# A change to a kernel

A Trainium2 kernel in raw Bass. Each change is traced through the code before it is run; then its result is given, and at the end why.

## The inputs

From the reference program:

~~~python
D_MODEL = 1024
BATCH = 1
SEQ = 256
DEPTH = 2
MIX_WIDTH = D_MODEL
GROUP_WIDTH = MIX_WIDTH // 4
HEAD_DIM = 64
H_A = GROUP_WIDTH // HEAD_DIM
H_IDX = 4
D_IDX = 64
TOPK_MAX = 256
H_B = GROUP_WIDTH // HEAD_DIM
MLA_Q_RANK = 256
MLA_KV_RANK = 128
MLA_NOPE = 64
MLA_ROPE = 32
MLA_V = 64
ROPE_THETA = 10000.0
H_C = GROUP_WIDTH // HEAD_DIM
S5_GROUP_CH = 16
S5_GROUPS = GROUP_WIDTH // S5_GROUP_CH
S5_STATE = 64
REL_BUCKETS = 32
REL_MAX_DIST = 128
PEER_HEADS = 8
PEER_KEYS = 128
PEER_N = PEER_KEYS * PEER_KEYS
PEER_DKEY = 256
PEER_TOPK = 16
PEER_CHUNK = 128
Q_BLOCK = 128
EPS = 1e-6
IN_SIZES = (H_A * HEAD_DIM, H_A * HEAD_DIM, H_A * HEAD_DIM,
            H_IDX * D_IDX, D_IDX, H_IDX,
            MLA_Q_RANK, MLA_KV_RANK, MLA_ROPE,
            H_C * HEAD_DIM, H_C * HEAD_DIM, H_C * HEAD_DIM, H_C,
            GROUP_WIDTH)
IN_WIDTH = sum(IN_SIZES)
kernel_name = "hybrid_dsa_mla_fox_s5_peer_block"
~~~

The reference program's inputs, by name, type and shape:

~~~text
x: float32 [1, 256, 1024]
c: float32 [1, 1024]
positions: int32 [1, 256]
rel_bias: float32 [32, 4]
ada_w: float32 [2, 1024, 6144]
ada_b: float32 [2, 6144]
norm1_g: float32 [2, 1024]
w_in: float32 [2, 1024, 2536]
mla_q_norm_g: float32 [2, 256]
mla_kv_norm_g: float32 [2, 128]
mla_w_uq: float32 [2, 256, 384]
mla_w_ukv: float32 [2, 128, 512]
fox_b_f: float32 [2, 4]
s5_A_re: float32 [2, 16, 64]
s5_A_im: float32 [2, 16, 64]
s5_log_dt: float32 [2, 16]
s5_B_re: float32 [2, 16, 64, 16]
s5_B_im: float32 [2, 16, 64, 16]
s5_C_re: float32 [2, 16, 16, 64]
s5_C_im: float32 [2, 16, 16, 64]
s5_D: float32 [2, 256]
s5_w_glu: float32 [2, 256, 256]
s5_b_glu: float32 [2, 256]
group_norm_g: float32 [2, 1024]
w_out: float32 [2, 1024, 1024]
norm2_g: float32 [2, 1024]
peer_w_q: float32 [2, 1024, 2048]
peer_subkeys1: float32 [2, 128, 128]
peer_subkeys2: float32 [2, 128, 128]
peer_u: float32 [2, 16384, 1024]
peer_v: float32 [2, 16384, 1024]
final_g: float32 [1024]
~~~

## The kernel

This version passes the check below. Parts that the changes do not touch are left out, as marked.

~~~python
from contextlib import ExitStack
import numpy as np
import concourse.bass as bass
from concourse import mybir
F32 = mybir.dt.float32
F32R = mybir.dt.float32r
I32 = mybir.dt.int32
U32 = mybir.dt.uint32
ALU = mybir.AluOpType
ACT = mybir.ActivationFunctionType
AX_X = mybir.AxisListType.X
P = 128
DEPTH = 2
D = 1024
KT = D // P
T = 256
TT = T // P
# ... lines 18 to 21 left out
NOPE = 64
ROPE = 32
EPS = 1e-6
TOPK = 64
BUCKETS = 32
# ... lines 27 to 40 left out
PERM = [0, 2, 1, 3]
MIX_BLOCKS = ["du0", "du1", "aq0", "B0", "ik", "iq0", "B1", "iq1", "fq0", "fk0", "fk1", "fq1", "fv0", "fv1",
              "ckv", "cq0", "aq1", "cq1", "ak0", "av0", "av1", "ak1", "kr", "UQ", "UKV"]
ADA = 6 * KT
PQ = 2 * PH
MIX = len(MIX_BLOCKS) + KT
LAYER_BLOCKS = MIX + PQ + 2 * KEYS
N_MAIN = ADA + DEPTH * LAYER_BLOCKS
N_BLOCKS = N_MAIN + (DEPTH - 1) * ADA
# ... lines 50 to 55 left out
QUADS = T // 4
# ... lines 57 to 75 left out
def columns(sizes):
    at, out = 0, {}
    for name, n in sizes:
        out[name] = (at, at + n)
        at += n
    return out, at
CONST_AT, N_CONST = columns([("ident", P), ("ones", P), ("iota", P),
                             ("freq", 3), ("phase", 3), ("mul", 3), ("thr", BUCKETS - 1), ("neghalf", TT)])
MIXC_AT, N_MIXC = columns([("utri", TT * T), ("causal", P + T), ("time", T)])
SMALL_AT, N_SMALL = columns([("n1g", KT), ("n2g", KT), ("adab", ADA), ("qg", 2), ("kvg", 1), ("gng", KT), ("lre", NS5),
                             ("lim", NS5), ("ldt", NS5), ("D", 2), ("bglu", 2), ("iwcf", KT * 8), ("bf", HEADS),
                             ("sk1", P), ("sk2", P)])
VEC_AT, N_VEC = columns([("c", KT), ("fg", KT), ("rel", BUCKETS * HEADS)])
# ... lines 89 to 95 left out
def constants():
    k = np.zeros((P, N_CONST), np.float32)
    km = np.zeros((P, N_MIXC), np.float32)
    def put(name, v):
        a, at = (k, CONST_AT) if name in CONST_AT else (km, MIXC_AT)
        a[:, at[name][0]:at[name][1]] = v
# ... lines 102 to 108 left out
    put("iota", p[None, :])
# ... lines 110 to 113 left out
    scale = (NOPE + ROPE) ** -0.5
# ... lines 115 to 117 left out
    put("mul", np.stack([np.where(p < NOPE + ROPE, scale, scale * sign), np.ones(P), sign], axis=1))
# ... lines 119 to 124 left out
def build(nc, stream, s5w, consts, mixc, small, vec, pos, x_in, out):
    with ExitStack() as ctx:
        def sb(name, shape, dt=F32):
            return ctx.enter_context(nc.sbuf_tensor(name, shape, dt))
        def sem(name):
            return ctx.enter_context(nc.semaphore(name))
        base = (nc.sbuf_base + 31) // 32 * 32
        ctx.enter_context(nc.sbuf_tensor("slab", [P, 20480], F32))
        def at_byte(name, at, shape, dt=F32):
            return nc.alloc_sbuf_tensor_at(name, [P] + shape, dt, offset=base + at, align_bytes=32)
        KB = 1024
        ring = at_byte("ring", 0, [RING, BLOCK])
        split_hi = at_byte("split_hi", 16 * KB, [SPLIT, BLOCK], F32R)
        split_lo = at_byte("split_lo", 32 * KB, [SPLIT, BLOCK], F32R)
        tables = at_byte("tables", 16 * KB, [HEADS * (P + T) + 3 * T])
        KM = at_byte("KM", 26 * KB, [N_MIXC])
        s5raw = at_byte("s5raw", 32 * KB, [1024])
        hT = at_byte("hT", 48 * KB, [KT, T])
        h_hi = at_byte("h_hi", 48 * KB, [KT, T], F32R)
        w_hi = at_byte("w_hi", 72 * KB, [SPLIT, T], F32R)
        w_lo = at_byte("w_lo", 76 * KB, [SPLIT, T], F32R)
# ... lines 146 to 154 stand in the diff
        ynT = at_byte("ynT", 72 * KB, [KT, T])
        t5 = tables[:, 0:HEADS * (P + T)].rearrange("p (q s) -> p q s", q=HEADS)
        rope = tables[:, HEADS * (P + T):].rearrange("p (r t) -> p r t", r=3)
        xT = sb("xT", [P, KT, T])
        grid = sb("grid", [P, KEYS * T])
        K = sb("K", [P, N_CONST])
        S = sb("S", [P, DEPTH, N_SMALL])
        V = sb("V", [P, N_VEC])
        mod2 = sb("mod2", [P, DEPTH, ADA])
        tiny = sb("tiny", [P, 217])
        g3 = grid[:, :].rearrange("p (a t) -> p a t", a=KEYS)
        def g(at, *shape):
            n = int(np.prod(shape))
            v = grid[:, at:at + n]
            if len(shape) == 2:
                v = v.rearrange("p (a b) -> p a b", a=shape[0])
            if len(shape) == 3:
                v = v.rearrange("p (a b c) -> p a b c", a=shape[0], b=shape[1])
            return v
        du = g(0, 2, T)
# ... lines 175 to 215 left out
        nlogf = at_byte("nlogf", 64 * KB, [TT, HEADS, P])
# ... lines 217 to 233 left out
        sc1 = tn(KT)
        sc2 = tn(KT)
        dt5, lr5, th5, mag5, phi5, phh5, phl5, ta5, tb5, tc5, cre5, cim5 = [tn(NS5) for _ in range(12)]
        zf = tn(TT * HEADS)
        mnf = tn(TT * HEADS)
        azf = tn(TT * HEADS)
        lf = tn(TT * HEADS)
        logf = tn(TT * HEADS)
        cumf = tn(TT * HEADS)
        nmx = tn(2 * HEADS)
        sums = tn(2 * HEADS)
        rs = tn(2 * HEADS)
        yss = tn(2)
        yrs = tn(2)
        v8 = tn(8)
        posc = tn(2)
        epst = tn(1)
        junk = tn(1)
        zero = tn(1)
        drel = at_byte("drel", 70 * KB + 512, [(BUCKETS - 1) * HEADS])
# ... lines 254 to 259 stand in the diff
        idxf = at_byte("idxf", 75 * KB, [PH, 2, PK])
        icf = at_byte("icf", 76 * KB, [2, PH, PK])
        icu = at_byte("icu", 77 * KB, [PH, PK], U32)
        icu2 = at_byte("icu2", 77 * KB + 512, [PH, PK], U32)
        gsum = tn(PH)
        posi = grid[:, 4096:4096 + T + TT].bitcast(I32)
        posf = g(0, T)
        ang = g(512, 3, T)
        kk = g(1536, 3, T)
        kw = g(2560, 3, T)
        dist = g(29440, P + T)
        FIRST = BUCKETS - 1 - 4 * (ADA // KT)
        ge = at_byte("ge", 32 * KB, [FIRST, P + T], F32R)
        diag = at_byte("diag", 48 * KB, [2, HEADS, 2, P], F32R)
        ACC0 = 8192
        def const(name):
            if name in MIXC_AT:
                return KM[:, MIXC_AT[name][0]:MIXC_AT[name][1]]
# ... lines 278 to 283 stand in the diff
        bank = ctx.enter_context(nc.psum_tensor("bank", [P, 8, 512], F32))
        def region(p):
            return bank[:, p % 2, 0:T]
        def pair(w):
            return bank[:, 2 + 2 * w:4 + 2 * w, :].rearrange("p b c -> p (b c)")
        def turned(w):
            return pair(w).rearrange("p (q j t) -> p q j t", q=HEADS, j=TT)
        const_in, small_in, vec_in, pos_in, x_loaded = (sem(n) for n in ("const_in", "small_in", "vec_in", "pos_in", "x_loaded"))
        slot_filled = [sem(f"slot_filled{i}") for i in range(RING)]
        block_used = sem("block_used")
        s5w_in = sem("s5w_in")
        silu_ready = sem("silu_ready")
        region_filled, act_taken, dve_taken = sem("region_filled"), sem("act_taken"), sem("dve_taken")
        sq_ready, xr_ready, h_ready = sem("sq_ready"), sem("xr_ready"), sem("h_ready")
        rope_arg, rope_sin, rope_ready = sem("rope_arg"), sem("rope_sin"), sem("rope_ready")
        s5_exp, s5_lr, s5_mag, trig_arg, trig_ready, trig_arg2 = (sem(n) for n in ("s5_exp", "s5_lr", "s5_mag", "trig_arg", "trig_ready", "trig_arg2"))
        scanned, im_ready = sem("scanned"), sem("im_ready")
        bu_ready, bu_taken, re_ready = sem("bu_ready"), sem("bu_taken"), sem("re_ready")
        g5_ready, sq5_ready, s5_out = sem("g5_ready"), sem("sq5_ready"), sem("s5_out")
        sqB_ready, latent_ready = sem("sqB_ready"), sem("latent_ready")
        f_abs, f_exp, f_log, logf_ready, cb_ready, mc_ready = (sem(n) for n in ("f_abs", "f_exp", "f_log", "logf_ready", "cb_ready", "mc_ready"))
        dots_ready, relu_ready = sem("dots_ready"), sem("relu_ready")
        logits_ready, logits_taken, max_ready, probs_ready = (sem(n) for n in ("logits_ready", "logits_taken", "max_ready", "probs_ready"))
        pt_ready, pt_taken, pv_done, pv_taken = sem("pt_ready"), sem("pt_taken"), sem("pv_done"), sem("pv_taken")
        yss_ready, yrs_ready, yn_ready = sem("yss_ready"), sem("yrs_ready"), sem("yn_ready")
        kr_ready = sem("kr_ready")
        gate_max, gate_exp, picked, pick_ready = sem("gate_max"), sem("gate_exp"), sem("picked"), sem("pick_ready")
# ... lines 311 to 316 stand in the diff
        dist_ready, ge_ready, diag_ready, bucket_added, t5_ready = (sem(n) for n in ("dist_ready", "ge_ready", "diag_ready", "bucket_added", "t5_ready"))
        hotA, hotB = [[hots[:, j, part, :, :] for j in range(2)] for part in range(2)]
        spilled, mixc_in, tables_in = (sem(n) for n in ("spilled", "mixc_in", "tables_in"))
        ada_used, ada_columns = (sem(n) for n in ("ada_used", "ada_columns"))
        ada_filled = [sem(f"ada_filled{i}") for i in range(2)]
        hi_ready, lo_ready, late_lo, h_split = sem("hi_ready"), sem("lo_ready"), sem("late_lo"), sem("h_split")
        vhi_ready, v_ready, v_used = sem("vhi_ready"), sem("v_ready"), sem("v_used")
        turned_picks = sem("turned_picks")
        spill = nc.dram_tensor("spill", (P, HEADS * (P + T) + 3 * T), F32).ap()
        block = ctx.enter_context(nc.Block())
        def mix_at(l):
            return ADA + l * LAYER_BLOCKS
        def early_at(l):
            return mix_at(l) + MIX
        @block.sync
        def _(sp):
            sp.dma_start(V[:, :], vec).then_inc(vec_in, 16)
            for s in range(RING):
                sp.dma_start(ring[:, s, :], stream[s]).then_inc(slot_filled[s], 16)
                if s == 1:
                    sp.dma_start(K[:, :], consts).then_inc(const_in, 16)
                    sp.dma_start(posi, pos).then_inc(pos_in, 16)
                    sp.dma_start(S[:, :, :], small).then_inc(small_in, 16)
# ... lines 340 to 353 left out
            for l in range(DEPTH):
# ... lines 355 to 358 left out
                if l + 1 == DEPTH:
# ... lines 360 to 368 left out
                            sp.wait_ge(ada_used, i * 8 + (ADA + k - 1))
                            sp.dma_start(ada_ring[:, k % 2, :], stream[bass.ds(i * 8 + (N_MAIN + l * ADA + k), 1)]
                                         .rearrange("o p c -> (o p) c")).then_inc(ada_filled[k % 2], 16)
                segment(late + RING + 120, LATE - 120, v_ready, l * KEYS + SPLIT + 120)
            sp.wait_ge(out_ready, 1)
            sp.dma_start(out, hT[:, :, :]).then_inc(out_stored, 16)
            sp.wait_ge(out_stored, 16)
        @block.gpsimd
        def _(pool):
            gp = nc.gpsimd
            for l in range(DEPTH):
                for n in range(6):
                    pool.wait_ge(yss_ready, 6 * l + n + 1)
                    gp.tensor_tensor(yrs[:, n % 2:n % 2 + 1], yss[:, n % 2:n % 2 + 1], const("neghalf")[:, 0:1],
                                     ALU.pow).then_inc(yrs_ready, 1)
                e0 = early_at(l)
                def low(i, j):
                    pool.wait_ge(hi_ready, i * SPLIT + (l * EARLY + j + 1))
                    gp.tensor_tensor(split_lo[:, j, :], ring[:, (e0 + j) % RING, :], split_hi[:, j, :].bitcast(F32), ALU.subtract)\
                        .then_inc(lo_ready, 1)
# ... lines 389 to 394 stand in the diff
            t = take(l, f"yt{n}")
            for k in range(2):
                last = nc.scalar.activation(ynT[:, kt0 + k, i * P:i * P + P], t[:, k * P:k * P + P], ACT.Copy,
                                            scale=small_of(l, "gng")[:, kt0 + k:kt0 + k + 1])
            last.then_inc(act_taken, 1)
        @block.scalar
        def _(act):
            steps = [0]
            def link(ins):
                steps[0] += 1
                ins.then_inc(act_step, 1)
                act.wait_ge(act_step, steps[0])
            def take(l, name):
                p = l * N_REG + REG_POS[name]
                act.wait_ge(region_filled, p + 1)
                return region(p)
            def copy(l, name, dst, scale=1.0):
                return nc.scalar.activation(dst, take(l, name)[:, 0:dst.free_size()], ACT.Copy, scale=scale)\
                    .then_inc(act_taken, 1)
            def root(l, name, n, dst):
                nc.scalar.activation(dst, take(l, name), ACT.Sqrt, bias=epst[:, 0:1], scale=1.0 / n).then_inc(act_taken, 1)
# ... lines 416 to 422 left out
            nc.scalar.activation(siluc[:, :], V[:, VEC_AT["c"][0]:VEC_AT["c"][1]], ACT.Sigmoid).then_inc(silu_ready, 1)
            act.wait_ge(dist_ready, 1)
            act.wait_ge(const_in, 16)
            def diagonals(b, j):
                for q in range(HEADS):
                    for part, d in enumerate((drel_hi[:, :].bitcast(F32), drel_lo)):
                        last = nc.scalar.activation(diag[:, j, q, part, :], ident, ACT.Copy, scale=d[:, bass.ds(b * HEADS + PERM[q], 1)])
# ... lines 430 to 441 left out
            for q in range(HEADS):
                at = VEC_AT["rel"][0] + PERM[q]
                nc.scalar.activation(t5[:, q, :], bank[:, 2 + q, 0:P + T], ACT.Identity, bias=V[:, at:at + 1]).then_inc(t5_ready, 1)
            for l in range(DEPTH):
# ... lines 446 to 457 left out
                for k in range(KT):
                    act.wait_ge(xr_ready, 2 * KT * l + k + 1)
                    nc.scalar.activation(hT[:, k, :], sq[:, k, :], ACT.Identity, bias=mod2[:, l, k:k + 1],
                                         scale=sc1[:, k:k + 1]).then_inc(h_ready, 1)
                def rows(name, dst, i):
                    nc.scalar.activation(dst[:, :, i * P:i * P + P], take(l, name).rearrange("p (a b) -> p a b", a=TT),
                                         ACT.Copy).then_inc(act_taken, 1)
                def relu(i):
                    w = (i + 1) * P
                    act.wait_ge(dots_ready, TT * l + i + 1)
                    nc.scalar.activation(soft[:, i, :, 0:w], pair(i).rearrange("p (q s) -> p q s", q=HEADS)[:, :, 0:w],
                                         ACT.Relu).then_inc(relu_ready, 1)
                def exponents(n):
                    w = (n % 2 + 1) * P
                    act.wait_ge(max_ready, 6 * l + n + 1)
                    for q in range(HEADS):
                        h = PERM[q]
                        last = nc.scalar.activation(soft[:, n % 2, q, 0:w], soft[:, n % 2, q, 0:w], ACT.Exp,
                                                    bias=nmx[:, 4 * (n % 2) + q:4 * (n % 2) + q + 1],
# ... lines 477 to 486 left out
                nc.scalar.activation(sinT, phase, ACT.Sin, scale=TWOPI).then_inc(trig_ready, 1)
                copy(l, "du1", du[:, 1, :])
                act.wait_ge(trig_arg2, l + 1)
                nc.scalar.activation(cosT, tmp, ACT.Sin, scale=-TWOPI).then_inc(trig_ready, 1)
# ... lines 491 to 500 left out
                nc.scalar.activation(lf, azf, ACT.Exp, scale=-1.0).then_inc(f_exp, 1)
                act.wait_ge(f_exp, l + 1)
                nc.scalar.activation(lf, lf, ACT.Ln, bias=1.0).then_inc(f_log, 1)
# ... lines 504 to 547 left out
                for i in range(2):
                    nc.scalar.activation(sg5[:, i, :], take(l, f"glu{i}"), ACT.Sigmoid, bias=small_of(l, "bglu")[:, i:i + 1])\
# ... lines 550 to 572 left out
                for k in range(KT):
                    act.wait_ge(xr_ready, 2 * KT * l + KT + k + 1)
                    for dst in (h_hi, h_full):
                        last = nc.scalar.activation(dst[:, k, :], sq[:, k, :], ACT.Identity,
                                                    bias=mod2[:, l, 3 * KT + k:3 * KT + k + 1], scale=sc2[:, k:k + 1])
# ... lines 578 to 586 left out
                            copy(l, f"sc{h - 1}_{i}", scores[:, i * PH + h - 1, :])
                first = KEYS // 2 * l
                def gelu_pair(i, j):
                    act.wait_ge(a_ready, i * 4 + (first + j + 1))
                    for w in range(2):
                        high(PQ + 2 * j + w + SPLIT, i, 8)
                    nc.scalar.activation(grid[:, bass.ds(i * (8 * T) + j * 2 * T, 2 * T)], bank[:, j, :],
                                         ACT.Gelu_apprx_tanh).then_inc(gelu_done, 1)
                def gelus(i):
                    for j in range(4):
                        gelu_pair(i, j)
                with act.Fori(0, 6, 1) as i:
                    gelus(i)
                for i in range(TT):
                    act.wait_ge(gate_max, TT * l + i + 1)
                    nc.scalar.activation(vc[:, i, :, :], vc[:, i, :, :], ACT.Exp).then_inc(gate_exp, 1)
                gelus(6)
                def column_hots(q):
                    for t in range(4):
                        at = 4 * q + t
# ... lines 607 to 619 stand in the diff
                        for q in range(2):
                            column_hots(q)
                    gelu_pair(7, j)
                def weights_high():
                    act.wait_ge(w_ready, QUADS * (l + 1))
                    for j in range(SPLIT):
                        nc.scalar.activation(w_hi[:, j, :], grid[:, j * T:j * T + T], ACT.Copy).then_inc(vhi_ready, 1)
                for p in range(LATE_PAIRS):
                    a0 = FIRST_LATE + 2 * p
                    n = 8 * (p + 1)
                    for q in (2 * p, 2 * p + 1):
                        if q + 2 < QUADS:
                            act.wait_ge(g_ready, QUADS * l + q + 1)
                            column_hots(q + 2)
                    if p == LATE_PAIRS - 1:
                        weights_high()
                    act.wait_ge(a_ready, first + FIRST_LATE // 2 + p + 1)
                    for w in range(2):
                        high(PQ + a0 + w + SPLIT)
                    both = bank[:, p % 4, :].rearrange("p (b t) -> p b t", b=2)
# ... lines 640 to 656 left out
                for c in range(2):
                    nc.scalar.activation(y_rows[:, 1, c * 512:c * 512 + 512], bank[:, 6 + c, :], ACT.Copy).then_inc(y_copied, 1)
            squares(x_done, DEPTH - 1)
            act.wait_ge(region_filled, DEPTH * N_REG + 1)
            nc.scalar.activation(rstd, bank[:, 0, 0:T], ACT.Sqrt, bias=epst[:, 0:1], scale=1.0 / D).then_inc(act_taken, 1)
        @block.vector
        def _(dve):
# ... lines 664 to 675 left out
            v.tensor_tensor(siluc, siluc, V[:, VEC_AT["c"][0]:VEC_AT["c"][1]], ALU.mult).then_inc(silu_ready, 1)
# ... lines 677 to 680 left out
            r0 = VEC_AT["rel"][0]
            dve.wait_ge(vec_in, 16)
            link(v.tensor_tensor(drel[:, :], V[:, r0 + HEADS:r0 + BUCKETS * HEADS], V[:, r0:r0 + (BUCKETS - 1) * HEADS], ALU.subtract))
            v.tensor_scalar(dist[:, 0:P], posf[:, 0:P], posc[:, 0:1], -1.0, ALU.subtract, ALU.mult)
            v.tensor_scalar(dist[:, P:P + T], posf, posc[:, 1:2], -1.0, ALU.subtract, ALU.mult)
            link(v.tensor_copy(drel_hi[:, :], drel[:, :]))
            v.tensor_tensor(drel_lo[:, :], drel[:, :], drel_hi[:, :].bitcast(F32), ALU.subtract).then_inc(dist_ready, 1)
# ... lines 688 to 707 left out
            def add_biases(l, b):
                dve.wait_ge(ada_columns, ADA // KT * (l + 1))
                link(v.tensor_tensor(mod2[:, l, :], bank[:, b, 0:ADA], small_of(l, "adab"), ALU.add))
# ... lines 711 to 732 left out
            for l in range(DEPTH):
# ... lines 734 to 749 left out
                link(v.tensor_tensor(tb5, ta5, phi5, ALU.subtract))
                link(v.tensor_tensor(phh5, ta5, tb5, ALU.subtract))
                link(v.tensor_tensor(phl5, phi5, phh5, ALU.subtract))
# ... lines 753 to 758 left out
                link(v.tensor_tensor(phase, phase, tmp, ALU.subtract))
# ... lines 760 to 762 left out
                v.tensor_tensor(phase, phase, tmp, ALU.subtract).then_inc(trig_arg, 1)
                dve.wait_ge(trig_arg, l + 1)
                link(v.tensor_scalar(tmp, phase, 0.25, None, ALU.add))
                v.scalar_tensor_tensor(tmp, tmp, 0.5, tmp, ALU.is_gt, ALU.subtract).then_inc(trig_arg2, 1)
                c3 = cosT.rearrange("p (j t) -> p j t", j=NS5)
                s3 = sinT.rearrange("p (j t) -> p j t", j=NS5)
                def turned_real(m):
                    dve.wait_ge(bu_ready, 2 * l + m + 1)
                    s = slice(1024 * m, 1024 * m + 1024)
# ... lines 772 to 774 left out
                def turned_imaginary(m):
                    s = slice(1024 * m, 1024 * m + 1024)
# ... lines 777 to 779 left out
                    link(v.tensor_tensor(vim[:, s], vim[:, s], rot, ALU.subtract))
# ... lines 781 to 787 left out
                def coefficients():
# ... lines 789 to 797 left out
                    link(v.tensor_tensor(cim5, cim5, phi5, ALU.subtract))
# ... lines 799 to 810 left out
                    link(v.tensor_tensor(csre, csre, s5t, ALU.subtract))
                    v.tensor_tensor(csim, cre, cib, ALU.mult)
                    link(v.tensor_tensor(s5t, cim, crb, ALU.mult))
                    link(v.scalar_tensor_tensor(csim, csim, -1.0, s5t, ALU.mult, ALU.subtract))
                def scan(k):
                    for j in (2 * k, 2 * k + 1):
                        s = slice(T * j, T * j + T)
# ... lines 818 to 827 left out
                def scored(i):
                    w = (i + 1) * P
                    at = 0 if i == 0 else P
# ... lines 831 to 836 left out
                    link(v.tensor_tensor(work[:, 0:w], score[:, 0:w], causal[:, at:at + w], ALU.add))
                    best(i, 4)
                def masked(i):
                    w = (i + 1) * P
                    at = 0 if i == 0 else P
                    best(i, TOPK // 8 - 4)
                    link(v.tensor_scalar(work[:, 0:w], work[:, 0:w], TAKEN / 2, -BIG, ALU.is_ge, ALU.mult))
                    link(v.tensor_tensor(work[:, 0:w], work[:, 0:w], causal[:, at:at + w], ALU.add))
# ... lines 845 to 848 left out
                    link(v.tensor_tensor(mA[:, :, at:at + w], t5[:, :, at:at + w],
                                         work[:, 0:w].unsqueeze(1).broadcast_to([P, HEADS, w]), ALU.add))
                def forget_logs():
                    dve.wait_ge(f_log, l + 1)
                    v.tensor_tensor(logf, mnf, lf, ALU.subtract)
                    link(v.tensor_tensor(azf, lf, mnf, ALU.subtract))
# ... lines 855 to 858 left out
                def forget_mask(i):
                    w = (i + 1) * P
                    at = 0 if i == 0 else P
# ... lines 862 to 864 left out
                    for q in range(HEADS):
                        h = PERM[q]
                        last = v.scalar_tensor_tensor(mC[:, q, at:at + w], pair(0)[:, h * T:h * T + w],
                                                      cumf[:, i * HEADS + h:i * HEADS + h + 1], causal[:, at:at + w],
                                                      ALU.add, ALU.add)
                    last.then_inc(mc_ready, 1)
                def maxima(n):
                    grp, i = n // 2, n % 2
                    w = (i + 1) * P
                    at = 0 if i == 0 else P
# ... lines 875 to 878 left out
                    m = [mC[:, :, at:at + w], mA[:, :, at:at + w],
                         causal[:, at:at + w].unsqueeze(1).broadcast_to([P, HEADS, w])][grp]
# ... lines 881 to 887 left out
                def outputs(n):
# ... lines 889 to 896 left out
                    v.tensor_tensor(y3, bank[:, 6 + i, 0:GW].rearrange("p (h d) -> p h d", h=HEADS),
# ... lines 898 to 907 left out
                hi = slice(64, P)
# ... lines 909 to 952 left out
                v.tensor_tensor(vre, vre, phase, ALU.subtract).then_inc(re_ready, 1)
# ... lines 954 to 981 left out
                for k in range(KT):
                    dve.wait_ge(h_ready, 2 * KT * l + KT + k + 1)
                    v.tensor_tensor(h_lo[:, k, :], h_full[:, k, :], h_hi[:, k, :].bitcast(F32), ALU.subtract).then_inc(h_split, 1)
                dve.wait_ge(h_split, (l + 1) * KT)
                for i in range(TT):
# ... lines 987 to 1004 left out
                        link(v.max(vc[:, i, h, 8:16], cand))
                        link(v.max_index(icu[:, h, 8:16], vc[:, i, h, 8:16], cand))
                    v.tensor_copy(gsum, vc[:, i, :, 0])
                    v.tensor_copy(idxf[:, :, :, :], idxu[:, :, :, :])
                    link(v.tensor_scalar(icu2[:, :, :], icu[:, :, :], 4, None, ALU.logical_shift_right))
                    link(v.tensor_copy(icf[:, 0, :, :], icu2[:, :, :]))
                    link(v.tensor_scalar(icu2[:, :, :], icu[:, :, :], PK - 1, None, ALU.bitwise_and))
                    link(v.tensor_copy(icf[:, 1, :, :], icu2[:, :, :]))
                    v.tensor_tensor(vc[:, i, :, :], vc[:, i, :, :], gsum.unsqueeze(2).broadcast_to([P, PH, PK]), ALU.subtract)\
                        .then_inc(gate_max, 1)
                    hot = onehot.rearrange("p (h k j) -> p h k j", h=PH, k=PK)
                    hot3 = onehot.rearrange("p (n j) -> p n j", j=PK)
                    for w in range(2):
                        link(v.tensor_tensor(hot3, icf[:, w, :, :].rearrange("p h k -> p (h k)").unsqueeze(2).broadcast_to([P, P, PK]),
                                             iota[:, 0:PK].unsqueeze(1).broadcast_to([P, P, PK]), ALU.is_equal))
                        link(v.tensor_tensor(hot, hot, idxf[:, :, w, :].unsqueeze(2).broadcast_to([P, PH, PK, PK]), ALU.mult))
                        link(v.tensor_reduce(res[:, i, w, :], hot3, AX_X, ALU.add))
                for i in range(TT):
                    dve.wait_ge(gate_exp, TT * l + i + 1)
                    link(v.tensor_reduce(gsum, vc[:, i, :, :], AX_X, ALU.add))
                    link(v.reciprocal(gsum, gsum))
# ... lines 1026 to 1037 stand in the diff
                    at = slice(4 * q, 4 * q + 4)
                    gates = bank[:, 4 + q % 4, :].rearrange("p (t a) -> p a t", t=4)
                    dve.wait_ge(gelu_done, pair0 + q // 2)
                    v.tensor_tensor(g3[:, 0:done, at], g3[:, 0:done, at], gates[:, 0:done, :], ALU.mult)
                    v.tensor_copy(g3[:, done:KEYS, at], gates[:, done:KEYS, :]).then_inc(w_ready, 1)
                def late_low(e):
                    dve.wait_ge(hi_ready, l * EARLY + e + 1)
                    v.tensor_tensor(split_lo[:, e % SPLIT, :], ring[:, (early_at(l) + e) % RING, :],
                                    split_hi[:, e % SPLIT, :].bitcast(F32), ALU.subtract).then_inc(late_lo, 1)
                def weigh_late(p):
                    n = 8 * (p + 1)
                    a0 = FIRST_LATE + 2 * p
                    dve.wait_ge(gelu_done, pair0 + p + 1)
                    dve.wait_ge(w_ready, QUADS * l + 2 * p + 2)
                    v.tensor_tensor(g3[:, a0:a0 + 2, 0:n], g3[:, a0:a0 + 2, 0:n], late_gelu[:, p % 2, :, 0:n], ALU.mult)\
                        .then_inc(late_done, 1)
                def weights_low():
                    for j in range(SPLIT):
                        dve.wait_ge(vhi_ready, l * KEYS + j + 1)
                        v.tensor_tensor(w_lo[:, j, :], grid[:, j * T:j * T + T], w_hi[:, j, :].bitcast(F32), ALU.subtract)\
# ... lines 1058 to 1060 left out
                for p in range(LATE_PAIRS):
                    for q in (2 * p, 2 * p + 1):
                        dve.wait_ge(g_ready, QUADS * l + q + 1)
                        weigh(q)
                        if q + 2 < QUADS:
# ... lines 1066 to 1073 left out
                def low(i, n, j):
                    s = j % SPLIT
                    dve.wait_ge(vhi_ready, i * n + (l * KEYS + SPLIT + j + 1))
                    v.tensor_tensor(split_lo[:, s, :], ring[:, (late + j) % RING, :], split_hi[:, s, :].bitcast(F32), ALU.subtract)
                    v.tensor_tensor(w_lo[:, s, :], grid[:, bass.ds(i * (n * T) + (SPLIT + j) * T, T)],
                                    w_hi[:, s, :].bitcast(F32), ALU.subtract).then_inc(v_ready, 1)
# ... lines 1080 to 1089 left out
                if l + 1 < DEPTH:
# ... lines 1091 to 1103 left out
                for c in range(2):
                    v.tensor_copy(y_rows[:, 0, c * 512:c * 512 + 512], bank[:, 4 + c, :]).then_inc(y_copied, 1)
                for m in range(KT):
                    dve.wait_ge(y_turned, l * KT + m + 1)
                    v.scalar_tensor_tensor(xT[:, m, :], bank[:, m, 0:T],
                                           mod2[:, l, 5 * KT + m:5 * KT + m + 1], xT[:, m, :], ALU.mult, ALU.add).then_inc(x_done, 1)
                dve.wait_ge(x_done, (l + 1) * KT)
            dve.wait_ge(act_taken, DEPTH * PER_TAKER["act"] + 1)
            link(v.reciprocal(rstd, rstd))
            f0 = VEC_AT["fg"][0]
            for m in range(KT):
                last = v.scalar_tensor_tensor(hT[:, m, :], xT[:, m, :], V[:, f0 + m:f0 + m + 1], rstd, ALU.mult, ALU.mult)
            last.then_inc(out_ready, 1)
        @block.tensor
        def _(pe):
            mm = nc.tensor.matmul
# ... lines 1120 to 1137 left out
            def project(l, name, rhs, cols=slice(0, P), rows=slice(0, P)):
                b = load()
                r = free_region(l, name)
                for k in range(KT):
                    last = mm(r[:, :], b[:, k, :], rhs[:, k, :], start=(k == 0), stop=(k == KT - 1))
                return last
            def sums_of(l, name, src, n, squares=None):
                r = free_region(l, name)
                for k in range(n):
                    if squares is not None:
                        pe.wait_ge(sq_ready, squares + k + 1)
                    last = mm(r, ones, src[:, k, :], start=(k == 0), stop=(k == n - 1))
# ... lines 1150 to 1152 left out
            def keep_running(n):
                for _ in range(n):
                    mm(bank[:, 6, 0:P], ident, ones, start=True, stop=True)
            def ada_sums(b, i, acc):
                for m in range(KT):
                    last = mm(bank[:, b, bass.ds(i * KT + m, 1)], acc[:, m * P:m * P + P], ones[:, 0:1], start=True, stop=True)
                last.then_inc(ada_columns, 1)
            pe.wait_ge(const_in, 16)
            def add_bucket(b, slot, j):
                pe.wait_ge(ge_ready, b + 1)
                pe.wait_ge(diag_ready, b + 1)
                for q in range(HEADS):
                    for part in range(2):
                        last = mm(bank[:, 2 + q, 0:P + T], diag[:, j, q, part, :], ge[:, slot, :],
                                  start=isinstance(b, int) and b + part == 0, stop=False, skip_group_check=True)
# ... lines 1168 to 1178 left out
            for l in range(DEPTH):
# ... lines 1180 to 1186 left out
                def transposed(name):
                    b = load()
                    r = free_region(l, name)
                    for k in range(KT):
                        last = mm(r, b[:, k, :], hT[:, k, :], start=(k == 0), stop=(k == KT - 1))
# ... lines 1192 to 1195 left out
                def by_rows(name):
                    b = load()
                    r = free_region(l, name)
                    for i in range(TT):
                        for k in range(KT):
                            last = mm(r[:, i * P:i * P + P], hT[:, k, i * P:i * P + P], b[:, k, :], start=(k == 0), stop=(k == KT - 1))
# ... lines 1202 to 1205 left out
                def s5_inputs(m):
# ... lines 1207 to 1210 left out
                    for part in range(2):
                        for j in range(4):
                            last = mm(pair(part)[:, j * T:j * T + T], b[:, 4 * part + j, :], du[:, m, :], start=True, stop=True)
# ... lines 1214 to 1217 left out
                def head_logits(w, i, q_of, k_of):
                    n = (i + 1) * P
                    for q in range(HEADS):
                        h = PERM[q]
                        last = mm(pair(w)[:, q * T:q * T + n], q_of(h)[:, i * P:i * P + P], k_of(h)[:, 0:n], start=True, stop=True)
# ... lines 1223 to 1226 left out
                def index_weights():
# ... lines 1228 to 1230 left out
                    for i in range(TT):
                        for k in range(KT):
                            last = mm(r[:, i * 8:i * 8 + 8], hT[:, k, i * P:i * P + P], w8[:, k, :], start=(k == 0), stop=(k == KT - 1))
# ... lines 1234 to 1239 left out
                def forget_sums():
# ... lines 1241 to 1243 left out
                    for i in range(TT):
                        for j in range(i + 1):
                            last = mm(r[:, i * HEADS:i * HEADS + HEADS], utri[:, j, i * P:i * P + P], lg[:, j, :], start=(j == 0), stop=(j == i))
                    last.then_inc(region_filled, 1)
                def forget_columns():
                    pe.wait_ge(relu_ready, TT * (l + 1))
                    for h in range(HEADS):
                        for j in range(TT):
                            last = mm(pair(0)[:, h * T:h * T + T], nlogf[:, j, h, :], utri[:, j, :], start=(j == 0), stop=(j == TT - 1))
# ... lines 1253 to 1257 left out
                def latent_queries():
# ... lines 1259 to 1261 left out
                    for h in range(HEADS):
                        r = free_region(l, f"qB{h}")
                        for k in range(2):
                            last = mm(r, wq[:, k, h, :], cqn[:, k, :], start=(k == 0), stop=(k == 1))
# ... lines 1266 to 1269 left out
                def latent_keys():
                    b = load()
                    wkv = b.rearrange("p k c -> p (k c)")
                    for h in range(HEADS):
                        r = free_region(l, f"kB{h}")
                        mm(r[0:NOPE], wkv[:, h * NOPE:h * NOPE + NOPE], ckvn, start=True, stop=True).then_inc(region_filled, 1)
                    return wkv
                def latent_values(wkv):
                    for i in range(TT):
                        r = free_region(l, f"vB{i}")
                        mm(r, ckvn[:, i * P:i * P + P], wkv[:, GW:2 * GW], start=True, stop=True).then_inc(region_filled, 1)
                    to_free[0] += 1
                def s5_outputs():
                    pe.wait_ge(re_ready, l + 1)
                    pe.wait_ge(im_ready, l + 1)
                    for m in range(2):
                        r = free_region(l, f"y5_{m}")
                        for j in range(4):
                            jj = 4 * m + j
                            for c, (w, x5) in enumerate(((csre, vre), (csim, vim))):
                                last = mm(r[C5 * j:C5 * j + C5], w[:, jj, :], x5[:, jj * T:jj * T + T], start=(c == 0), stop=(c == 1))
                        last.then_inc(region_filled, 1)
                def s5_gates():
                    pe.wait_ge(g5_ready, 2 * (l + 1))
                    for m in range(2):
                        r = free_region(l, f"glu{m}")
                        for k in range(2):
                            last = mm(r, wglu[:, k, m * P:m * P + P], g5[:, k, :], start=(k == 0), stop=(k == 1))
# ... lines 1298 to 1326 left out
                def weighted(n):
# ... lines 1328 to 1330 left out
                    for q in range(HEADS):
# ... lines 1332 to 1336 left out
                        for j in range(i + 1):
                            last = mm(bank[:, 6 + i, h * HD:h * HD + HD], pT[:, q, j, :], val[:, j, h * HD:h * HD + HD],
# ... lines 1339 to 1402 left out
                for m in range(KT):
# ... lines 1404 to 1410 left out
                    for j, k in enumerate(order):
# ... lines 1412 to 1414 left out
                        last = mm(r, b[:, k, :], ynT[:, k, :], start=(j == 0), stop=(j == KT - 1))
# ... lines 1416 to 1421 left out
                sk = [small_of(l, "sk1"), small_of(l, "sk2")]
                def exact(dst, hi, lo, x_hi, x_lo, start, stop, group=True):
                    mm(dst, hi, x_hi, start=start, stop=False, skip_group_check=not group)
                    mm(dst, hi, x_lo, start=False, stop=False, skip_group_check=not group)
                    return mm(dst, lo, x_hi, start=False, stop=stop, skip_group_check=not group)
                def times_h(dst, s, first=False):
                    hi, lo = [t[:, s, :].rearrange("p (k c) -> p k c", k=KT) for t in (split_hi, split_lo)]
                    for k in range(KT):
                        if first:
                            pe.wait_ge(h_split, l * KT + k + 1)
                        last = exact(dst, hi[:, k, :], lo[:, k, :], h_hi[:, k, :], h_lo[:, k, :], k == 0, k == KT - 1)
                    return last
                def keys(h):
                    pe.wait_ge(act_taken, taken_count(l, f"pq{h}_1")[1])
                    for i in range(TT):
                        r = free_region(l, f"sc{h}_{i}")
                        for w in range(2):
                            last = mm(r[:, w * P:w * P + P], qT[:, 2 * (h % 2) + w, i * P:i * P + P], sk[w], start=True, stop=True)
# ... lines 1440 to 1449 left out
                def expert_rows(i, first_turn, js=range(8)):
                    for j in js:
                        pe.wait_ge(lo_ready, i * 8 + (l * POOL_LOWS + PQ + j + 1))
                        if j % 2 == 0 and not first_turn:
                            pe.wait_ge(gelu_done, i * 4 + (pairs + j // 2 - 3))
                        last = times_h(bank[:, j // 2, (j % 2) * T:(j % 2) * T + T], (PQ + j) % SPLIT)
                        if j % 2:
                            last.then_inc(a_ready, 1)
                expert_rows(0, True)
                with pe.Fori(1, 7, 1) as i:
                    expert_rows(i, False)
                expert_rows(7, False, range(0, 4))
                pe.wait_ge(pv_taken, 6 * (l + 1))
                pe.wait_ge(picked, TT * (l + 1))
                for i in range(TT):
                    for r3 in range(3):
                        last = nc.tensor.transpose(bank[:, 6 + i, r3 * P:r3 * P + P], res[:, i, r3, :], ident)
                last.then_inc(turned_picks, 1)
                expert_rows(7, False, range(4, 8))
                q0 = QUADS * l
                def gate_grids(i, q, first_turn):
                    pe.wait_ge(hot_ready, i * 8 + (q0 + q + 1))
# ... lines 1472 to 1479 stand in the diff
                        gate_grids(i, j, first_turn)
                        if first_turn and j < SPLIT:
                            pe.wait_ge(lo_ready, l * POOL_LOWS + PQ + FIRST_LATE + j + 1)
                        else:
                            pe.wait_ge(late_lo, i * 8 + (l * DVE_LOWS + j - SPLIT + 1))
                        if j % 2 == 0:
                            pe.wait_ge(gelu_done, i * 4 + (pairs + FIRST_LATE // 2 + j // 2 - 3))
                        last = times_h(bank[:, j // 2, (j % 2) * T:(j % 2) * T + T], (PQ + j) % SPLIT)
                        if j % 2:
                            last.then_inc(a_ready, 1)
                late_rows(0, True)
                with pe.Fori(1, QUADS // 8, 1) as i:
                    late_rows(i, False)
                pe.wait_ge(w_ready, QUADS * (l + 1))
                def output_row(s, first=False):
                    for r in range(TT):
                        for n, (half_w, half_v) in enumerate(((w_hi, split_hi), (w_hi, split_lo), (w_lo, split_hi))):
                            for c in range(2):
                                last = mm(bank[:, 4 + 2 * r + c, :], half_w[:, s, r * P:r * P + P],
                                          half_v[:, s, c * 512:c * 512 + 512], start=first and n == 0, stop=False, skip_group_check=True)
# ... lines 1500 to 1508 left out
                if l + 1 < DEPTH:
# ... lines 1510 to 1518 left out
                for m in range(KT):
                    for r in range(TT):
                        last = nc.tensor.transpose(bank[:, m, r * P:r * P + P],
                                                   y_rows[:, r, m * P:m * P + P], ident)
                    last.then_inc(y_turned, 1)
            w, c = taken_count(DEPTH - 1, REGIONS[-1][0])
            pe.wait_ge(act_taken, c)
            for k in range(KT):
                pe.wait_ge(sq_ready, 2 * KT * DEPTH + k + 1)
                last = mm(bank[:, 0, 0:T], ones, sq[:, k, :], start=(k == 0), stop=(k == KT - 1))
# ... lines 1529 to 1533 left out
def layer_blocks(i, l, dst):
# ... lines 1535 to 1541 left out
    for name in MIX_BLOCKS:
# ... lines 1543 to 1548 left out
        elif name in ("B0", "B1"):
            m = int(name[1])
            b = np.zeros((P, 2, 4, P), np.float32)
            for part, w in enumerate((i["s5_B_re"][l], i["s5_B_im"][l])):
                for gg in range(8):
                    s = (gg % 2) * 64
                    b[gg * 16:gg * 16 + 16, part, gg // 2, s:s + 64] = w[8 * m + gg].T
# ... lines 1556 to 1566 left out
        dst[n] = b
        n += 1
    for m in range(KT):
        dst[n] = column_block(i["w_out"][l][:, m * P:m * P + P])
        n += 1
    for m in range(PQ):
        dst[n] = column_block(i["peer_w_q"][l][:, m * P:m * P + P])
        n += 1
    dst[n:n + KEYS] = i["peer_u"][l].reshape(KEYS, P, KT, P).transpose(0, 3, 2, 1).reshape(KEYS, P, BLOCK)
    n += KEYS
    dst[n:n + KEYS] = i["peer_v"][l].reshape(KEYS, P, BLOCK)
def small_columns(i, l):
    s = np.zeros((P, N_SMALL), np.float32)
    def put(name, a):
        s[:, SMALL_AT[name][0]:SMALL_AT[name][1]] = a
# ... lines 1582 to 1598 left out
    put("sk1", i["peer_subkeys1"][l].T)
    put("sk2", i["peer_subkeys2"][l].T)
    return s
def s5_columns(i, l):
    s = np.zeros((P, 1024), np.float32)
    for part, w in enumerate((i["s5_C_re"][l], i["s5_C_im"][l])):
        for gg in range(16):
            j, r = gg // 2, (gg % 2) * 64
            at = part * 256 + j * C5 + (gg % 2) * 16
            s[r:r + 64, at:at + 16] = w[gg].T
    s[:, 512:] = i["s5_w_glu"][l].reshape(2, P, GW).transpose(1, 0, 2).reshape(P, 512)
    return s
def kernel(**inputs):
# ... lines 1612 to 1615 left out
    for l in range(DEPTH):
        at = N_MAIN + (l - 1) * ADA if l else 0
        stream[at:at + ADA] = i["ada_w"][l].reshape(KT, P, ADA // KT, BLOCK).transpose(2, 0, 1, 3).reshape(ADA, P, BLOCK)
        at = ADA + l * LAYER_BLOCKS
        layer_blocks(i, l, stream[at:at + LAYER_BLOCKS])
    s5w = np.stack([s5_columns(i, l) for l in range(DEPTH)])
    small = np.stack([small_columns(i, l) for l in range(DEPTH)], axis=1)
# ... lines 1623 to 1637 left out
~~~

## The check

Each version is built for the chip and then run in the instruction-level simulator with its race detector on. The run must end, and the outputs must be finite and agree with the reference within bounds. A version can fail by a data race, a semaphore race, a deadlock, NaN or inf, wrong values, a read of memory that it has not written, or a refusal by the build. The simulator fills memory that was never written with NaN and refuses most reads of bytes that still belong to an earlier tile.

## Change 1, to the kernel above

~~~diff
--- before.py
+++ after.py
@@ -146,9 +146,10 @@
         y_rows = at_byte("y_rows", 48 * KB, [TT, D])
         stage = at_byte("stage", 56 * KB, [2048])
         h_lo = at_byte("h_lo", 56 * KB, [KT, T], F32R)
-        hots = at_byte("hots", 72 * KB, [2, 2, 4, P])
+        hots = at_byte("hots", 72 * KB, [2, 2, 4, P], F32R)
         ada_ring = at_byte("ada_ring", 56 * KB, [2, BLOCK])
-        pick = at_byte("pick", 64 * KB, [3, T])
+        pick = at_byte("pick", 64 * KB, [2, T])
+        gate_hi = at_byte("gate_hi", 66 * KB, [T], F32R)
         res = at_byte("res", 67 * KB, [TT, 3, P])
         ada_acc = at_byte("ada_acc", 64 * KB, [BLOCK])
         late_gelu = at_byte("late_gelu", 67 * KB, [2, 2, T])
@@ -254,6 +255,7 @@
         drel_hi = at_byte("drel_hi", 71 * KB, [(BUCKETS - 1) * HEADS], F32R)
         drel_lo = at_byte("drel_lo", 71 * KB + 512, [(BUCKETS - 1) * HEADS])
         wk = at_byte("wk", 71 * KB, [256])
+        hot_lo_ab = at_byte("hot_lo_ab", 71 * KB, [2, P], F32R)
         vals = at_byte("vals", 72 * KB, [PH, 2, PK])
         idxu = at_byte("idxu", 73 * KB, [PH, 2, PK], U32)
         vc = at_byte("vc", 74 * KB, [TT, PH, PK])
@@ -278,6 +280,10 @@
             return K[:, CONST_AT[name][0]:CONST_AT[name][1]]
         def small_of(l, name):
             return S[:, l, SMALL_AT[name][0]:SMALL_AT[name][1]]
+        gate_lo = S[:, 0, SMALL_AT["sk1"][0]:SMALL_AT["sk2"][1]]
+        hot_lo_c = at_byte("hot_lo_c", 216 * KB + 4 * (N_CONST + 6), [P], F32R)
+        hot_lo_d = at_byte("hot_lo_d", 216 * KB + 4 * (N_CONST + DEPTH * N_SMALL + VEC_AT["rel"][0]), [P], F32R)
+        hot_lo = [hot_lo_ab[:, 0, :], hot_lo_ab[:, 1, :], hot_lo_c[:, :], hot_lo_d[:, :]]
         ident, ones, iota = const("ident"), const("ones"), const("iota")
         utri = const("utri").rearrange("p (j t) -> p j t", j=TT)
         causal = const("causal")
@@ -311,6 +317,7 @@
         a_ready, gelu_done = sem("a_ready"), sem("gelu_done")
         hot_ready, g_ready, w_ready, late_done = sem("hot_ready"), sem("g_ready"), sem("w_ready"), sem("late_done")
         hot_step, column_ready = sem("hot_step"), sem("column_ready")
+        gates_split, lo_hot_ready = sem("gates_split"), sem("lo_hot_ready")
         x_done, y_copied, y_turned = sem("x_done"), sem("y_copied"), sem("y_turned")
         out_ready, out_stored = sem("out_ready"), sem("out_stored")
         dve_step, act_step, zero_ready = sem("dve_step"), sem("act_step"), sem("zero_ready")
@@ -389,6 +396,15 @@
                 with pool.Fori(0, POOL_LOWS // SPLIT, 1) as i:
                     for j in range(SPLIT):
                         low(i, j)
+                pool.wait_ge(pick_ready, TT * (l + 1))
+                pool.wait_ge(gates_split, 2 * TT * (l + 1))
+                for q in range(QUADS):
+                    if l or q:
+                        pool.wait_ge(g_ready, QUADS * l + q)
+                    for t in range(4):
+                        at = 4 * q + t
+                        last = gp.tensor_scalar(hot_lo[t], iota, pick[:, 0, at:at + 1], gate_lo[:, at:at + 1], ALU.is_equal, ALU.mult)
+                    last.then_inc(lo_hot_ready, 1)
         def out_rows(act, l, n, take):
             grp, i = n // 2, n % 2
             kt0 = [4, 0, 2][grp]
@@ -607,13 +623,13 @@
                         last = nc.scalar.activation(hotB[q % 2][:, t, :], iota, ACT.Abs, scale=-1.0, bias=pick[:, 1, at:at + 1])
                     last.then_inc(hot_step, 1)
                     act.wait_ge(hot_step, QUADS * l + q + 1)
-                    nc.scalar.activation(hotB[q % 2][:, :, :], hotB[q % 2][:, :, :], ACT.Relu, scale=-1.0, bias=1.0)\
+                    nc.scalar.activation(hotB[q % 2][:, :, :], hotB[q % 2][:, :, :].bitcast(F32), ACT.Relu, scale=-1.0, bias=1.0)\
                         .then_inc(column_ready, 1)
                 for j in range(4):
                     if j == 2:
                         act.wait_ge(turned_picks, l + 1)
                         for i in range(TT):
-                            nc.scalar.activation(pick[:, :, i * P:i * P + P], bank[:, 6 + i, 0:3 * P].rearrange("p (r t) -> p r t", r=3),
+                            nc.scalar.activation(pick[:, :, i * P:i * P + P], bank[:, 6 + i, 0:2 * P].rearrange("p (r t) -> p r t", r=2),
                                                  ACT.Copy).then_inc(pick_ready, 1)
                     if j == 3:
                         act.wait_ge(pick_ready, TT * (l + 1))
@@ -1026,12 +1042,21 @@
                     v.tensor_tensor(res[:, i, 2, :].rearrange("p (h k) -> p h k", h=PH), vc[:, i, :, :],
                                     gsum.unsqueeze(2).broadcast_to([P, PH, PK]), ALU.mult).then_inc(picked, 1)
                     dve.wait_ge(picked, TT * l + i + 1)
+                dve.wait_ge(turned_picks, l + 1)
+                for i in range(TT):
+                    part = slice(i * P, i * P + P)
+                    v.tensor_copy(gate_hi[:, part], bank[:, 6 + i, 2 * P:3 * P]).then_inc(gates_split, 1)
+                    dve.wait_ge(gates_split, 2 * (TT * l + i) + 1)
+                    v.tensor_tensor(gate_lo[:, part], bank[:, 6 + i, 2 * P:3 * P], gate_hi[:, part].bitcast(F32), ALU.subtract)\
+                        .then_inc(gates_split, 1)
+                dve.wait_ge(gates_split, 2 * TT * (l + 1))
                 dve.wait_ge(pick_ready, TT * (l + 1))
                 pair0 = KEYS // 2 * l + FIRST_LATE // 2
                 def row_hots(q):
                     for t in range(4):
                         at = 4 * q + t
-                        last = v.tensor_scalar(hotA[q % 2][:, t, :], iota, pick[:, 0, at:at + 1], pick[:, 2, at:at + 1], ALU.is_equal, ALU.mult)
+                        last = v.tensor_scalar(hotA[q % 2][:, t, :], iota, pick[:, 0, at:at + 1],
+                                               gate_hi[:, at:at + 1].bitcast(F32), ALU.is_equal, ALU.mult)
                     last.then_inc(hot_ready, 1)
                 def weigh(q):
                     done = FIRST_LATE + 2 * (q // 2)
@@ -1472,8 +1497,11 @@
                     pe.wait_ge(column_ready, i * 8 + (q0 + q + 1))
                     if not first_turn or q >= 4:
                         pe.wait_ge(w_ready, i * 8 + (q0 + q - 3))
+                    pe.wait_ge(lo_hot_ready, i * 8 + (q0 + q + 1))
                     for t in range(4):
-                        last = mm(bank[:, 4 + q % 4, t * P:t * P + P], hotB[q % 2][:, t, :], hotA[q % 2][:, t, :], start=True, stop=True)
+                        dst = bank[:, 4 + q % 4, t * P:t * P + P]
+                        mm(dst, hotB[q % 2][:, t, :], hotA[q % 2][:, t, :], start=True, stop=False)
+                        last = mm(dst, hotB[q % 2][:, t, :], hot_lo[t], start=False, stop=True)
                     last.then_inc(g_ready, 1)
                 def late_rows(i, first_turn):
                     for j in range(8):
~~~

### Trace

1. The diff, in order.
- `hots` becomes F32R, still 72 to 80 KB. `pick` shrinks from `[3, T]` to `[2, T]` (64 to 66 KB). `gate_hi` is new at 66 to 67 KB, F32R.
- `hot_lo_ab` is new at 71 KB, 1 KB long, over `drel_hi`, `drel_lo` and `wk`.
- `gate_lo` is `S[:, 0, sk1..sk2]`, 256 words. `hot_lo_c` and `hot_lo_d` are raw addresses above 216 KB. `hot_lo` lists four slots.
- Semaphores `gates_split` and `lo_hot_ready` are new.
- Pool gets 64 turns of four `tensor_scalar` per layer after its lows.
- ACT: a `.bitcast(F32)` read, and pick copies of two rows instead of three from banks 6 and 7.
- DVE: splits the gate row of banks 6 and 7 into `gate_hi` and `gate_lo`; `row_hots` scales by `gate_hi`.
- PE: waits `lo_hot_ready` and issues two matmuls per token into bank `4 + q % 4`.

2. Where do the raw addresses land? The slab is 20480*4 = 80 KB, `xT` is 8*256*4 = 8 KB, `grid` is 128*256*4 = 128 KB, so K starts at 216 KB. N_CONST = 3*128 + 9 + 31 + 2 = 426. With NS5 = 8 (two slices of 1024 over T = 256), N_SMALL = 8+8+48+2+1+8+24+2+2+64+4+256 = 427. V is 8+8+128 = 144 words. If allocations are packed, S starts at word 426 and V at 426 + 854 = 1280.

3. `hot_lo_c` starts at word 432, byte 1728 = 54*32, which is legal for `align_bytes=32`. Packed, it covers S words 6 to 133 of layer 0. `hot_lo_d` starts at 426 + 854 + 16 = 1296, byte 5184 = 162*32. Packed, that is exactly V's `rel`, 128 words, ending at V's end.

4. Does `sbuf_tensor` instead round every start to 32 bytes? Then S would start at 432 and V at 1288, and `hot_lo_d` would cover V words 8 to 135, taking in `fg`, which the last step reads with `V[:, f0 + m:f0 + m + 1]`. That would give wrong outputs. No printed line fixes the rounding. The pad of 6 appears only as the alignment of `hot_lo_c`, and the formula of `hot_lo_d` carries no pad; both fit a packed layout exactly. This remains the main uncertainty.

5. In the packed layout, who still needs the overwritten words? `hot_lo_c` takes n1g, n2g, adab, qg, kvg, gng, S5 vectors, D, bglu and part of iwcf of layer 0. Layer 1 uses `small_of(l, ...)` with l = 1, and layer 0's visible uses precede routing. `gate_lo` takes words 171 to 426, disjoint from 6 to 133. The `sk` reads by `keys` precede PE's `last.then_inc(turned_picks, 1)`, and the Trainium skill's tensor engine page states that matmuls complete in program order. DVE waits `turned_picks` before writing. `rel` is read at the start for `drel` and as the bias for `t5`; both are long finished, and `tables_in` with the spill buffer points to a reload in the next layer.

6. `hot_lo_ab` over `wk`: Pool waits `pick_ready` >= 2, which follows `turned_picks`, which follows `picked`, after DVE's routing work. In layer 1 DVE writes `wk` only after consuming g_ready up to 64, so PE's reads are over. `late_gelu` ends at 67 + 4 = 71 KB and `hots` begins at 72 KB. `ada_acc` (64 to 68 KB) covers `pick` and `gate_hi`. Pool's reads of `pick` end before `lo_hot_ready`, then `g_ready`, which DVE waits for before `weigh`. Its hidden writer cannot be checked further, but the bytes were already `pick`'s.

7. Pool's loop by hand. Layer 0, q = 0: no g_ready wait, four writes, `lo_hot_ready` = 1. PE waits for 1, issues eight matmuls, `g_ready` = 1. Pool q = 1 waits g_ready >= 1 and overwrites. q = 32 waits 32. q = 63 waits 63. Layer 1, q = 0 waits 64, the last of layer 0. PE waits `i * 8 + (q0 + q + 1)`: layer 1, i = 7, q = 7 gives 56 + 64 + 8 = 128 = 2*64. Counts agree. The single buffering is protected in both directions.
The increment sits only on t = 3. Does it cover the other three? Per core the share of each instruction runs in order, and completion of t = 3 needs all eight cores, so the earlier three are complete too. The constants and pointer scalars are read on each core's own partitions and come from other engines, so the stale cross-core case does not arise.

8. Could Pool's position deadlock? Its lows depend on ACT's `high`, whose last early calls lie in `gelu_pair(7, 3)`. That needs `a_ready` from `expert_rows(7, False, range(4, 8))`, which precedes every `lo_hot_ready` wait. ACT's first two `column_hots` need only `pick_ready`. So the lows finish, and Pool reaches the new loop. DVE's split needs only `turned_picks`. The next layer's `yss_ready` turns come after. No cycle.

9. `gates_split`: copy makes 1, wait 1, subtract makes 2; i = 1 waits 3, ends at 4; `2 * TT * (l + 1)` = 4, then 8. Only DVE increments it, on a FIFO engine. The subtract reads `gate_hi` after its wait, and `row_hots` reads it after the wait for all. Pool waits for all before using `gate_lo`. Closed.

10. Banks 6 and 7: ACT's copies (columns 0 to 255) and DVE's reads (256 to 383) both follow `turned_picks`, with nothing between them. The Trainium skill's PSUM page says that even read against read on one bank and quadrant raises a collision on silicon. Both accesses here are reads of disjoint columns, so there is no data hazard. Whether the simulator reports overlapping reads is not shown. ACT also has `gelu_pair(7, 1)` ahead of its copies, which tends to separate them. Doubt remains for B.

11. PE writes bank 6 at q = 2 without a `w_ready` wait on the first turn. It waits `hot_ready`, which DVE raises after its bank reads, and `column_ready`, which ACT raises after its copies. Closed. For each t, `start=True` then `start=False, stop=True` finish before the next t clears the bank's bits, so the product sums hi and lo correctly.

12. Operand legality: both matmul operands are now F32R, written as F32R by DVE, ACT and Pool. Pool touches no PSUM. The two pointer scalars, `pick` and `gate_lo`, are F32; on DVE `gate_hi` is bitcast to F32 to match. One-hot values 0 and 1 and the distances up to 127 fit reduced precision. Gate hi plus lo retains more than one rounded part, and the output stays accurate. The two-row copy fits `pick[:, :, ...]`, and `pick[:, 2, ...]` has no printed reader left.

13. Weighing: counts, ordering and arithmetic close. The riskiest new access is Pool's write of `hot_lo_d` over V, harmless under packed allocation because `rel` is dead and `fg` ends at word 1296; rounded allocation would make it F. The unsynchronised reads of banks 6 and 7 are a second possible fault (B). The address formula matches packing exactly, so a pass is the likelier forecast.

Verdict before the run: it passes the check (chance of passing: 64 in 100).

### Result

The version failed with a data race.

~~~text
PsumBankConflict: PSUM bank conflict (core 0): Activation READ(bank) and the earlier DVE READ(bank) both use PSUM bank 6, partitions 0-31, and nothing orders them: the earlier instruction is DVE instruction #627 and engine Activation is only synchronized with DVE instructions through #626.
Prior Instruction I-5315 : DVE TensorCopy wait:S[turned_picks]>=1 out=[dt.float32r@gate_hi_65_set:[[256, 128], [1, 128]]] in=[dt.float32@bank_set+3328:[[4096, 128], [1, 128]]]  update:S[gates_split]++1
Current Instruction I-2117 : ACT Activation wait:S[turned_picks]>=1 out=[dt.float32@pick_64_set:[[512, 128], [256, 2], [1, 128]]] in=[dt.float32@bank_set+3072:[[4096, 128], [1, 256]], 0, 1, 0] func=ActivationFunctionType.Copy  update:S[pick_ready]++1
~~~

## Trying a fix

Step 10 named this doubt: ACT's pick copy I-2117 and DVE's `tensor_copy` I-5315 (#627) both read bank 6 after `turned_picks` >= 1, unordered. A repair must order all DVE gate reads, banks 6 and 7, after ACT's copies; moving DVE's later `pick_ready` wait upward suffices.

~~~diff
--- before.py
+++ after.py
@@ -1044,4 +1044,5 @@
                     dve.wait_ge(picked, TT * l + i + 1)
                 dve.wait_ge(turned_picks, l + 1)
+                dve.wait_ge(pick_ready, TT * (l + 1))
                 for i in range(TT):
                     part = slice(i * P, i * P + P)
@@ -1051,5 +1052,4 @@
                         .then_inc(gates_split, 1)
                 dve.wait_ge(gates_split, 2 * TT * (l + 1))
-                dve.wait_ge(pick_ready, TT * (l + 1))
                 pair0 = KEYS // 2 * l + FIRST_LATE // 2
                 def row_hots(q):
~~~

`pick_ready` reaches `TT * (l + 1)` only when ACT has copied from both banks, so both DVE reads of each bank follow. ACT's copies wait on nothing that the split raises, so no cycle appears, and no count changes. The hidden risk is the raw address of `hot_lo_d`: rounded allocation would put it over `fg` and give wrong values. Packed allocation remains likelier, so a pass is expected. Chance of passing: 77 in 100.

The patched version read memory that it had not written, or went out of bounds.

~~~text
RuntimeError: Attempt to read data for sbuf tensor V (id: 32) accessed memory that's potentially conflicting with
  - hot_lo_d_86 (line 134, 
~~~

### A second try, on top of the first

The first fault no longer shows; another that it hid does. The message, cut after `line 134, `, says that a read of `V` meets bytes of `hot_lo_d`. Step 4 foresaw this. Only `fg` is still read from `V` after routing, in the last step. With starts rounded to 32 bytes, as `base` is, S starts at word 432 from K, ends at 432 + 854 = 1286, and V starts at 1288: `fg` is 1296 to 1303, `rel` 1304 to 1431. The offset of `hot_lo_d` omits both pads and gives 1296, so Pool overwrites `fg`. A repair can add the 6 and 2 pad words: 1304, byte 5216 = 163*32, lies exactly over dead `rel`. `hot_lo_c` already carries its 6 and lies on S's layer 0, clear of `gate_lo`.

~~~diff
--- before.py
+++ after.py
@@ -283,5 +283,5 @@
         gate_lo = S[:, 0, SMALL_AT["sk1"][0]:SMALL_AT["sk2"][1]]
         hot_lo_c = at_byte("hot_lo_c", 216 * KB + 4 * (N_CONST + 6), [P], F32R)
-        hot_lo_d = at_byte("hot_lo_d", 216 * KB + 4 * (N_CONST + DEPTH * N_SMALL + VEC_AT["rel"][0]), [P], F32R)
+        hot_lo_d = at_byte("hot_lo_d", 216 * KB + 4 * (N_CONST + 6 + DEPTH * N_SMALL + 2 + VEC_AT["rel"][0]), [P], F32R)
         hot_lo = [hot_lo_ab[:, 0, :], hot_lo_ab[:, 1, :], hot_lo_c[:, :], hot_lo_d[:, :]]
         ident, ones, iota = const("ident"), const("ones"), const("iota")
~~~

The 128 words now run from 1304 to 1431, ending with V, so neither `fg` nor `mod2` is touched, and `rel` is read only before the layers. No wait or count changes. The risk is a rounding coarser than 32 bytes, which would move V and leave `fg` covered, or a fault still hidden after the final read. The zero-waste fit and `base` favour 32, so a pass is likely. Chance of passing: 83 in 100.

The patched version passed the check.

The passing run confirms both patches together, not on a chip; no run tested the corrected `hot_lo_d` without the first patch. They cure both faults. Waiting for both copies gives up DVE's read of bank 6 beside ACT's copy of bank 7; a count of `TT * l + i + 1` inside the loop would keep it. The first try's "must order" is too strict about direction: the rule would be met as well if ACT's copies came after DVE's reads. "Only `fg` is still read" and "`rel` is read only before the layers" rest partly on left-out lines. The forecast "Packed allocation remains likelier" was wrong.

## Why change 1 failed

The rule, in the message and on the Trainium skill's PSUM page alike, is that two engines' accesses to one PSUM bank and quadrant need an order between them, reads included. A wait that both readers make on PE's increment supplies none. Before the change ACT copied all three rows itself, and DVE read only `pick`, behind `pick_ready`. The two reads would collide on a chip whenever they overlap in time (this kernel on a chip: not run).

The second rule is that a raw address laid over dead words of another tensor must count every pad that the allocator puts in front of its target. Without them the overlay can land on neighbouring words that are still wanted, and the simulator then refuses their next read.

The trace in hindsight. Step 10 reached the exact pair and then played it down. It cited the page on read against read, yet went on: "Both accesses here are reads of disjoint columns, so there is no data hazard." The same page says that disjoint columns still collide and that colliding readers mostly get wrong data. The step also left open whether the check reports such a pair; the run shows that it does.

Its other comfort, that `gelu_pair(7, 1)` "tends to separate them", is timing on ACT's queue and orders nothing against DVE.

Step 13 repeated the error: its "counts, ordering and arithmetic close" is false of the ordering, and it ranked this certain lack of order below an address formula. That formula was a real fault too: the run after the first patch refused a read of `V`. Step 4 had worked out the rounded layout and its harm, but held that both formulas "fit a packed layout exactly". The 6 in `hot_lo_c` also fits a rounded start of `S`, and `base` is rounded to 32 bytes in a printed line; both pointed to rounding.

To carry over. When a change lets two engines access one PSUM bank and quadrant, reads included, look for a wait, direct or through other engines, that puts one access after the other; a shared wait on the producer does not order two readers, and disjoint columns do not help. When it places a tile by a raw address over another tensor, recount the address with every rounding pad.
